# A change to a kernel

A Trainium2 kernel in raw Bass. Each change is traced through the code before it is run; then its result is given, and at the end why.

## The inputs

From the reference program:

~~~python
D_MODEL = 1024
BATCH = 1
SEQ = 1024
DEPTH = 1
DEC_BATCH = 8
DEC_SEQ = 16
PAST_LEN = 512
CHUNK = 64
RMS_EPS = 1e-6
L2_EPS = 1e-6
A_HEADS = 8
A_HEAD_DIM = 64
A_WIDTH = A_HEADS * A_HEAD_DIM
A_PREV_CHUNKS = 8
A_REACH = A_PREV_CHUNKS * CHUNK
A_BAND = A_REACH + CHUNK
MAX_REL = 128
B_HEADS = 4
B_DK = 128
B_DV = 128
B_KW = B_HEADS * B_DK
B_VW = B_HEADS * B_DV
B_CONV_CH = 2 * B_KW + B_VW
CONV_WIDTH = 4
D_FF = 4 * D_MODEL
IN_SPLIT_SIZES = (A_WIDTH, A_WIDTH, A_WIDTH, B_CONV_CH, B_VW, B_HEADS, B_HEADS, D_MODEL, D_MODEL)
IN_COLS = sum(IN_SPLIT_SIZES)
kernel_name = "hybrid_chunkband_attn_gated_deltanet_step"
_drawn_inputs = setup_inputs
def setup_inputs(seed: int = 0) -> dict:
    key = jax.random.key(seed)
    ks = jax.random.split(key, 24)
    f32 = jnp.float32
    cache_len = min(A_REACH, PAST_LEN)
    def nrm(k, shape, scale):
        return jax.random.normal(k, shape, f32) * scale
    def gain(k, shape):
        return 1.0 + 0.02 * jax.random.normal(k, shape, f32)
    return {
        'x_prompt': nrm(ks[0], (BATCH, SEQ, D_MODEL), 1.0),
        'x_sample': nrm(ks[1], (DEC_BATCH, DEC_SEQ, D_MODEL), 1.0),
        'cache_attn_k': nrm(ks[2], (DEPTH, DEC_BATCH, cache_len, A_HEADS, A_HEAD_DIM), 1.0),
        'cache_attn_v': nrm(ks[3], (DEPTH, DEC_BATCH, cache_len, A_HEADS, A_HEAD_DIM), 1.0),
        'state_conv': nrm(ks[4], (DEPTH, DEC_BATCH, CONV_WIDTH - 1, B_CONV_CH), 1.0),
        'state_delta': nrm(ks[5], (DEPTH, DEC_BATCH, B_HEADS, B_DK, B_DV), B_DK ** -0.5),
        'norm_mix_pre': gain(ks[6], (DEPTH, D_MODEL)),
        'w_in': nrm(ks[7], (DEPTH, D_MODEL, IN_COLS), D_MODEL ** -0.5),
        'rel_bias': nrm(ks[8], (DEPTH, A_HEADS, 2 * MAX_REL + 1), 0.2),
        'conv_w': nrm(ks[9], (DEPTH, CONV_WIDTH, B_CONV_CH), CONV_WIDTH ** -0.5),
        'a_log': jnp.log(jax.random.uniform(ks[10], (DEPTH, B_HEADS), f32, 1.0, 16.0)),
        'dt_bias': nrm(ks[11], (DEPTH, B_HEADS), 0.1),
        'delta_norm_w': gain(ks[12], (DEPTH, B_DV)),
        'w_proj_a': nrm(ks[13], (DEPTH, A_WIDTH, D_MODEL), A_WIDTH ** -0.5),
        'w_proj_b': nrm(ks[14], (DEPTH, B_VW, D_MODEL), B_VW ** -0.5),
        'w_out': nrm(ks[15], (DEPTH, D_MODEL, D_MODEL), D_MODEL ** -0.5),
        'norm_mix_post': gain(ks[16], (DEPTH, D_MODEL)),
        'norm_mlp_pre': gain(ks[17], (DEPTH, D_MODEL)),
        'w_up': nrm(ks[18], (DEPTH, D_MODEL, D_FF), D_MODEL ** -0.5),
        'w_down': nrm(ks[19], (DEPTH, D_FF, D_MODEL), D_FF ** -0.5),
        'norm_mlp_post': gain(ks[20], (DEPTH, D_MODEL)),
    }
def setup_inputs(seed=0):
    import zlib
    import numpy as np
    out = dict(_drawn_inputs(seed))
    spreads = {}
    factors = {'dt_bias': 3.915,
     'delta_norm_w': 37.28,
     'norm_mix_post': 10.265,
     'norm_mlp_pre': 37.399,
     'norm_mlp_post': 64.425,
     'rel_bias': 6.114,
     'cache_attn_k': 3.377}
    for name, (base, spread) in spreads.items():
        noise = np.random.default_rng([zlib.crc32(name.encode()), seed]).standard_normal(out[name].shape)
        drawn = base * np.exp(spread * noise) if base else spread * noise
        out[name] = __import__('jax').numpy.asarray(drawn.astype(out[name].dtype))
    for name, factor in factors.items():
        out[name] = (out[name] * factor).astype(out[name].dtype)
    return out
~~~

## The kernel

This version passes the check below. Parts that the changes do not touch are left out, as marked.

~~~python
import math
from contextlib import ExitStack
import concourse.bass as bass
from concourse import mybir
ALU = mybir.AluOpType
ACT = mybir.ActivationFunctionType
AX = mybir.AxisListType
F32 = mybir.dt.float32
F32R = mybir.dt.float32r
P = 128
D = 1024
DC = D // P
TP = 1024
NB, TS = 8, 16
T = TP + NB * TS
NT = T // P
NPT = TP // P
TG, NTG = 384, T // 384
# ... lines 19 to 26 left out
FF = 4 * D
# ... lines 28 to 35 left out
SLAB = 4 * DC * P
# ... lines 37 to 43 left out
def sems(env, tag, *names):
    made = [env.nc.alloc_semaphore(name=f"{tag}_{n}") for n in names]
    env.sems += made
    return made
# ... lines 48 to 50 left out
    env.sems = []
def weight_pipe(env, tag, memory):
    w = Env()
    w.raw, w.hi, w.lo = memory
    w.landed = sems(env, tag, *[f"w_landed{i}" for i in range(WRING)])
    w.hi_made, w.lo_made, w.prod = sems(env, tag, "w_hi_made", "w_lo_made", "prod")
# ... lines 57 to 63 left out
def split_hi(act, w, i, s, last=None):
# ... lines 65 to 84 left out
    squared, rooted, inv, diag_made, turned, gained, hi_made, lo_even, lo_odd, const, st_turned, st_copied, vec, gain_in = sems(
        env, "n", "squared", "rooted", "inv", "diag_made", "turned", "gained", "hi_made", "lo_even", "lo_odd",
        "const", "st_turned", "st_copied", "vec", "gain_in")
# ... lines 88 to 114 left out
        def split(act, g):
            act.wait_ge(gained, g + 1)
            act.activation(out_of(env.x_hi, g), h[:, g % HRING, :, :], ACT.Copy).then_inc(hi_made, 1)
# ... lines 118 to 272 left out
        env.proj_sent = ([(sem, 16 * count(len(ORDER), "out")) for sem in sent]
                         + [(sem, 16 * count(len(ORDER), "conv", "z")) for sem in y_sent])
        prod = w.prod
        wab, ab_land = env.wab, env.ab_land
        at = env.arena
# ... lines 278 to 301 left out
        NM, NE = 9, 10
        SKIP = S1 - S0
        sprod, sev, usum, uhi_made, ulo_made, x_dve, x_act = sems(
            env, "i", "seven_products", "seven_read", "w_sums", "w_sums_hi", "w_sums_lo", "x_sums_dve", "x_sums_act")
        at = (nc.sbuf_base + 31) // 32 * 32
        def low(name, shape):
            nonlocal at
            t, plain_ = (nc.alloc_sbuf_tensor_at(name + tag, shape, dt, offset=at)[:, :, :] for tag, dt in (("", F32R), ("_sum", F32)))
            at += 4 * math.prod(shape[1:])
            return t, plain_
        G0, G1, G2 = (slice(g * TG, (g + 1) * TG) for g in range(NTG))
        H0, H1 = slice(0, DC // 2), slice(DC // 2, DC)
# ... lines 314 to 321 left out
        X = {1: x_part["11"], 2: x_part["21"], 3: x_part["22"], 4: T_[4], 5: T_[1], 6: T_[2], 7: T_[3]}
        TSUM = {3: (x_part["22"], x_part["12"], ALU.subtract), 1: (x_part["12"], x_part["11"], ALU.subtract),
                2: (T_[3], x_part["11"], ALU.add), 4: (T_[2], x_part["21"], ALU.subtract)}
        U, U_sum = {}, {}
# ... lines 326 to 329 left out
        USUM = {7: (w11, w21, ALU.subtract), 5: (w21, w22, ALU.add), 6: (U_sum[5], w11, ALU.subtract),
                3: (w12, U_sum[6], ALU.subtract)}
        UORDER = (7, 5, 6, 3)
        PORDER = ("a", 1, 2, "b", 4, 6, 7, 5, 3)
        assert at <= nc.sbuf_usable_end
        at = env.arena + 2 * 4 * T
# ... lines 336 to 405 left out
            def x_sum_hi(k):
                act.wait_ge(x_dve, X_TOTAL[k])
                act.activation(T_[k][0], T_sum[k][1], ACT.Copy).then_inc(x_act, 1)
# ... lines 409 to 580 left out
                def m(k):
                    return bank[k][:, 0:TG]
# ... lines 583 to 686 left out
            def bank_free(i, k):
                first = {2: 1, "b": 2, 4: 3, 6: 4, 7: 5, 5: 6}
                last = {"a": 1, 1: 2, 2: 5, "b": 10}
                if k == 3:
                    pe.wait_ge(*read(i, 3))
                elif i > S0:
                    if k in last:
                        pe.wait_ge(*read(i - 1, last[k]))
                elif k in first:
                    pe.wait_ge(free, CREDIT + 6 * (S0 - 1) + first[k])
# ... lines 697 to 735 left out
    s_made, s_edge, s_read, s_part, p_made, p_scaled = sems(
        env, "a", "s_made", "s_edge", "s_read", "s_part", "p_made", "p_scaled")
# ... lines 738 to 761 left out
        late = env.c_at + 4 * CC * 256
# ... lines 763 to 794 left out
        def group(u):
            return 5 * (u // STEP) + u % STEP // 2
# ... lines 797 to 1175 left out
def stage_delta(env):
# ... lines 1177 to 1193 left out
        at = 0 if len(ns) == 4 or g + 1 == NG else 2
# ... lines 1195 to 1225 left out
        for g, mine in enumerate(GROUPS):
# ... lines 1227 to 1230 left out
        last = GROUPS[-1]
# ... lines 1232 to 1236 left out
        kind, n, s = item
# ... lines 1238 to 1251 left out
        for kind in ("grp", "prep", "scan", "heads", "fin"):
# ... lines 1253 to 1255 left out
    sem = {}
    for eng, what in (("pe", "products"), ("act", "moved"), ("dve", "combined"), ("pool", "masked")):
        for kind in ("grp", "prep", "scan", "heads", "fin"):
# ... lines 1259 to 1276 left out
    with ExitStack() as c:
        def sb(name, shape):
            return c.enter_context(nc.sbuf_tensor("d_" + name, shape, F32))
        def at(name, shape, offset):
            return nc.alloc_sbuf_tensor_at("d_" + name, shape, F32, offset=offset)
        C = [env.c0, at("c1", [P, CC, 4 * L], env.c_at + 4 * CC * 4 * L)]
# ... lines 1283 to 1292 left out
        X = [sb(f"x{i}", [P, 2, L]) for i in range(4)]
# ... lines 1294 to 1299 left out
        WU = [sb(f"wu{i}", [P, 512]) for i in range(8)]
# ... lines 1301 to 1318 left out
        B = [c.enter_context(nc.psum_tensor(f"d_B{i}", [P, 512], F32)) for i in range(8)]
# ... lines 1320 to 1560 left out
        def _(dve):
# ... lines 1562 to 1576 left out
            for item in SCHED:
# ... lines 1578 to 1580 left out
                if kind == "grp":
# ... lines 1582 to 1589 left out
                    else:
                        wait(dve, "act", *item)
                        cols = Z7[:, 256:256 + 4 * len(mine)].rearrange("p (c k q) -> p c k q", k=2, q=2)
# ... lines 1593 to 1683 left out
                else:
                    mine = GROUPS[n]
# ... lines 1686 to 1708 left out
        def _(pe):
# ... lines 1710 to 1716 left out
            for item in SCHED:
# ... lines 1718 to 1720 left out
                if kind == "grp":
                    mine = GROUPS[n]
# ... lines 1723 to 1725 left out
                    if s == "decay":
                        wait(pe, "pool", *item)
                        parts = ((0, 2, 1), (2, 4, 0)) if n == 0 else ((0, len(mine), 0),)
# ... lines 1729 to 1807 left out
                elif kind == "scan":
# ... lines 1809 to 1823 left out
                    elif s == "write":
                        wait(pe, "dve", "scan", n, "read")
                        wait(pe, "dve", "prep", n, "turn")
                        for x, p in XP:
                            dst = Z0[:, 256 + p * P:256 + p * P + P] if x else Z2[:, p * P:p * P + P]
# ... lines 1829 to 1866 left out
                else:
                    i = int(s[4])
                    mine = GROUPS[n]
# ... lines 1870 to 1874 left out
                            ins = pe.transpose(Z7[:, a:a + P], o[n % 2][:, 2 * i + cc, p, :], env.ident[:, :])
# ... lines 1876 to 1882 stand in the diff
              ("u", 1, 1)])
    for j in range(NP_):
        SLABS += [("d", j, 0), ("d", j, 1)]
        if j + 2 < NP_:
            SLABS += [("u", j + 2, 0), ("u", j + 2, 1)]
    slab = {key: n for n, key in enumerate(SLABS)}
    landing = {}
    total = [0, 0]
    for n, key in enumerate(SLABS):
# ... lines 1892 to 1902 stand in the diff
    g_in = sems(env, "t", *[f"gates_landed{i}" for i in range(G4)])
    sig, m_prod, m_free, m_scaled, m_sum, mh_made, ml_made = sems(
        env, "t", "sigmoids", "merge_products", "merge_free", "merge_scaled", "merge_sum", "merged_hi", "merged_lo")
    gain_in, gmlp_in, gout_in = sems(env, "t", "gain_landed", "gain_mlp_landed", "gain_out_landed")
    x_in = sems(env, "t", *[f"x_landed{i}" for i in range(XS)])
    r_out = sems(env, "t", *[f"resid_sent{i}" for i in range(XS)])
    o_prod, y0_made, sq0, base, sq1, root1, inv1, y_made, r_made, sq2, root2, inv2, h_made, turned, h_hi, h_lo = sems(
        env, "t", "o_products", "y0_made", "y0_squared", "y0_mean", "y1_squared", "root1", "inv1", "y_made",
# ... lines 1911 to 1916 stand in the diff
    with ExitStack() as c:
        where = env.tail_at
        def at(name, shape, dt=F32, offset=None):
            nonlocal where
            o = where if offset is None else offset
            if offset is None:
                where += (4 * math.prod(shape[1:]) + 31) // 32 * 32
            return nc.alloc_sbuf_tensor_at("t_" + name, shape, dt, offset=o)
# ... lines 1925 to 1927 left out
        xt = [at(f"x{i}", [P, D], offset=env.arena + 4 * (NT * 512 + i * D)) for i in range(XS)]
        acc = at("acc", [P, NT, D], offset=env.arena)
        HI = where
        xhi = at("act_hi", [P, DC, T], F32R)
# ... lines 1932 to 1944 stand in the diff
        tmp = [at(f"y{i}", [P, D], offset=GT + i * SLAB) for i in range(TS3)]
        W0 = where
        w0 = [[at(f"w0_{kind}{i}", [P, 2, 512], F32R, offset=W0 + (2 * i + k) * SLAB) for i in range(3)]
              for k, kind in enumerate(("hi", "lo"))]
# ... lines 1949 to 1960 stand in the diff
        hi0, lo0 = env.hi0, env.lo0
        B = [c.enter_context(nc.psum_tensor(f"t_B{i}", [P, 512], F32)) for i in range(8)]
        block = c.enter_context(nc.Block())
        def flat(t):
            return t[:, :, :].rearrange("p a b -> p (a b)")
        def made_in(key):
            if key[0] == "m":
                return ((hi0, lo0), (hi1, lo1))[key[1] % 2]
            if key[0] == "w":
                i = key[1]
                if i == 3:
                    return hi0, lo0
                return (w0[0][i], w0[1][i]) if i < 3 else (w1[0][i - 4], w1[1][i - 4])
            if key[0] == "u":
                return wm[0][key[2]], wm[1][key[2]]
            if key[1] == NP_ - 1:
                return wm[0][key[2]], wm[1][key[2]]
            return (wm[0][2], wm[1][2]) if key[2] == 0 else (hi0, lo0)
        MSTEP = [(m, g) for m in range(DC) for g in range(NTG)]
# ... lines 1980 to 1989 stand in the diff
            w_down = I["w_down"].rearrange("l (k p) n -> (l k) p n", p=P)
            w_out = I["w_out"].rearrange("l (c p) n -> p (l c) n", p=P)
            def load(n):
# ... lines 1993 to 1998 stand in the diff
                        sp.dma_start(dst[:, 4 * k:4 * k + 4, :], I[name].rearrange("l (c p) n -> p (l c) n", p=P)[
                            :, :, tile(key[1])]).then_inc(sem, 16)
                elif key[0] == "w":
                    half, i = divmod(key[1], 4)
# ... lines 2003 to 2011 stand in the diff
                    sp.wait_ge(ml_made, i - G4 + 1)
                row = (NSLAB[0] + m) * P
                for k in range(2):
                    sp.dma_start(gate[i % G4][:, k, :], env.proj[row + k * D:row + k * D + P, group(g)]
# ... lines 2016 to 2041 left out
            for n in (16, 17):
                load(n)
            for t in range(NT):
                sp.wait_ge(r_made, t + 1)
# ... lines 2046 to 2056 stand in the diff
                             ).then_inc(r_in[i], 16)
            yp = O_["y_prompt"].rearrange("a (t p) d -> (a t) p d", p=P)
# ... lines 2059 to 2062 left out
            for half in range(2):
                cols = slice(512 * half, 512 * half + 512)
                sp.wait_ge(out_dve, half + 1)
                sp.dma_start(ys[:, cols], acc[:, NT - 1, cols]).then_inc(sent, 16)
            sp.wait_ge(sent, 16 * (NT + 1))
        @block.gpsimd
        def _(pool):
            def split(n):
# ... lines 2071 to 2077 stand in the diff
                pool.tensor_tensor(ml[:, m, group(g)], gate[i % G4][:, 0, :], mh[:, m, group(g)].bitcast(F32),
                                   ALU.subtract).then_inc(ml_made, 1)
            for i in range(NM):
# ... lines 2081 to 2092 left out
            split(16)
            residual(1)
            split(17)
# ... lines 2096 to 2122 stand in the diff
                pool.tensor_tensor(acc[:, t, :], acc[:, t, :], rin[:, t, :], ALU.add).then_inc(out_pool, 1)
        @block.scalar
        def _(act):
            def split(n):
                key = SLABS[n]
                act.wait_ge(land[n % 2], landing[n]) if n > 1 else None
                if key[0] == "m" and key[1] >= 2:
                    act.wait_ge(m_prod, 3 * (key[1] - 1))
                elif key == ("w", 3):
# ... lines 2132 to 2144 stand in the diff
                    for cc in range(4):
                        act.activation(xhi[:, cc, group(0)], both[:, cc, group(0)], ACT.Copy).then_inc(act_hi, 1)
# ... lines 2147 to 2190 left out
            def first(t):
# ... lines 2192 to 2206 left out
            def h_high(t):
                act.wait_ge(turned, t + 1)
                for half in range(2):
                    act.activation(mh[:, 4 * half:4 * half + 4, tile(t)],
                                   B[1 + 2 * (t % 2) + half][:, :].rearrange("p (c m) -> p c m", m=P), ACT.Copy
                                   ).then_inc(h_hi, 1)
            for t in range(NT):
# ... lines 2214 to 2216 left out
                if t >= 2:
# ... lines 2218 to 2259 stand in the diff
                act.wait_ge(sq3, t + 1)
# ... lines 2261 to 2267 stand in the diff
            act.wait_ge(base3, 1)
            root(ss1[:, t:t + 1], rs1[:, t:t + 1], 1.0 / D, ssb[:, t:t + 1], root3)
        @block.vector
        def _(dve):
# ... lines 2272 to 2297 left out
            def first(t):
# ... lines 2299 to 2332 left out
            def finish(t):
                dve.wait_ge(root3, t + 1)
                dve.reciprocal(rs1[:, t:t + 1], rs1[:, t:t + 1]).then_inc(inv3, 1)
                dve.wait_ge(inv3, t + 1)
                if t == 0:
                    dve.wait_ge(gout_in, 16)
                dve.scalar_tensor_tensor(out=acc[:, t, :], in0=acc[:, t, :], scalar=rs1[:, t:t + 1], in1=gain3[:, :],
# ... lines 2340 to 2371 stand in the diff
            dve.wait_ge(gained3, 2)
            dve.wait_ge(r_in[2], 16)
            for half in range(2):
                cols = slice(512 * half, 512 * half + 512)
                dve.scalar_tensor_tensor(out=acc[:, NT - 1, cols], in0=tmp[0][:, cols], scalar=rs1[:, NT - 1:NT],
                                         in1=rin[:, NT - 1, cols], op0=ALU.mult, op1=ALU.add).then_inc(out_dve, 1)
        @block.tensor
        def _(pe):
            for i, (m, g) in enumerate(MSTEP):
# ... lines 2381 to 2384 left out
                h, lo = made_in(("m", m))
# ... lines 2386 to 2408 left out
            for o in range(2 * NT):
# ... lines 2410 to 2423 left out
                for cc in range(DC):
                    h, lo = (flat(x) for x in made_in(("w", 4 * half + cc // 2)))
# ... lines 2426 to 2428 left out
                        n += 1
# ... lines 2430 to 2504 stand in the diff
        env = Env()
        env.nc, env.inp, env.out, env.sems = nc, inp, out, []
        def sb(name, shape, dt=F32, c=ctx):
            return c.enter_context(nc.sbuf_tensor(name, shape, dt))
        env.ident = sb("ident", [P, P])
        env.eps = sb("eps", [P, 1])
        env.gains = sb("gains", [P, 1, DC])
        env.proj = nc.dram_tensor("proj", [sum(NSLAB) * P, T], F32).ap()
        env.resid = nc.dram_tensor("resid", [NT, P, D], F32).ap()
        env.arena = (nc.sbuf_base + 31) // 32 * 32
        env.both = sb("oa_ob", [P, DC, T])
        env.oa, env.ob = env.both[:, 0:4, :], env.both[:, 4:8, :]
        env.ob_at = env.arena + DC * T // 2 * 4
        env.tail_at = env.arena + DC * T * 4
        top = nc.sbuf_usable_end // 32 * 32 - 4 * SLAB
        env.raw = [nc.alloc_sbuf_tensor_at(f"t_raw{i}", [P, DC, P], F32, offset=top + i * SLAB) for i in range(2)]
        env.hi0, env.lo0 = (nc.alloc_sbuf_tensor_at(f"t_{kind}0", [P, DC, P], F32R, offset=top + (2 + i) * SLAB)
                            for i, kind in enumerate(("hi", "lo")))
        env.top = top
        with ExitStack() as mix:
# ... lines 2525 to 2543 left out
            with ExitStack() as qkv:
                with ExitStack() as xc:
# ... lines 2546 to 2553 left out
                    env.q, env.k, env.v = (
                        qkv.enter_context(nc.sbuf_tensor(n, [P, 4, T], F32, side="right")) for n in ("q", "k", "v"))
# ... lines 2556 to 2584 left out
~~~

## The check

Each version is built for the chip and then run in the instruction-level simulator with its race detector on. The run must end, and the outputs must be finite and agree with the reference within bounds. A version can fail by a data race, a semaphore race, a deadlock, NaN or inf, wrong values, a read of memory that it has not written, or a refusal by the build. The simulator fills memory that was never written with NaN and refuses most reads of bytes that still belong to an earlier tile. The race detector takes semaphore waits and drains, with what follows from them, as order. Queue order serves between TensorE's matmuls and transposes, except in the row-tile case below; on another engine it does not order a compute instruction's write after an earlier compute instruction's read, whatever the distance. It also counts as data races, when nothing orders them, two engines on one PSUM bank and 32-partition quadrant, reads included; two matmuls from different row tiles of one tiling mode into one bank and quadrant; and two Pool instructions in which different Q7 cores both read or both write the same 16 partitions, the cores being counted from each operand's start partition. A wait on an engine's compute instruction covers its earlier compute instructions. Most reads of SBUF or PSUM bytes last written under another tensor's name are refused, padding included.

## Change 1, to the kernel above

~~~diff
--- before.py
+++ after.py
@@ -1876,7 +1876,11 @@
                 did("pe", last if kind == "grp" else ins, item)
 def stage_tail(env):
     nc, I, O_ = env.nc, env.inp, env.out
-    NP_, ND = FF // (2 * P), 2 * NT
+    NH = FF // (2 * P)
+    NP_, ND = 2 * NH, 2 * NT
+    NT0 = TG // P
+    PORDER, UORDER = (1, 2, 4, 6, 3, 7, 5), (7, 5, 6, 3)
+    NM, NE = len(PORDER), 8
     G4, XS, TS3 = 4, 4, 3
     SLABS = ([("m", 0), ("m", 1), ("w", 0), ("m", 2), ("w", 1), ("m", 3), ("w", 2), ("m", 4), ("m", 5), ("m", 6),
               ("m", 7), ("w", 3), ("w", 4), ("w", 5), ("w", 6), ("w", 7), ("u", 0, 0), ("u", 0, 1), ("u", 1, 0),
@@ -1892,11 +1896,17 @@
         if n >= 2:
             total[n % 2] += 32 if key[0] == "m" else 16
         landing[n] = total[n % 2]
-    ups = [(0, 0, 0), (0, 0, 1), (0, 1, 0), (0, 1, 1), (0, 0, 2), (0, 1, 2)]
-    ups += [(j, a, g) for j in range(1, NP_) for a in range(2) for g in range(NTG)]
-    up_no = {key: e for e, key in enumerate(ups)}
-    def ups_done(j, a):
-        return 1 + max(up_no[j, a, g] for g in range(NTG))
+    hiddens = [(q, a, 0) for q in range(NH) for a in range(2)]
+    hiddens += [(q, a, g) for q in range(NH, NP_) for a, g in ((0, 1), (1, 2), (1, 1), (0, 2))]
+    hidden_no = {key: e for e, key in enumerate(hiddens)}
+    READ = {(0, 1): 3, (1, 2): 6, (1, 1): 7, (0, 2): 8}
+    def downs(q):
+        return range(2 * NT0) if q < NH else range(2 * NT0, ND)
+    def down_no(q, d):
+        q = min(q, NP_ - 2)
+        return 2 * NT0 * q + d if q < NH else 2 * NT0 * NH + (ND - 2 * NT0) * (q - NH) + d - 2 * NT0
+    def downs_until(q):
+        return down_no(q, downs(q)[0])
     land = sems(env, "t", "slab_landed0", "slab_landed1")
     hi_made, lo_made = sems(env, "t", "slab_hi", "slab_lo")
     act_hi, act_lo = sems(env, "t", "act_hi", "act_lo")
@@ -1911,6 +1921,8 @@
         "resid_made", "resid_squared", "root2", "inv2", "h_made", "h_turned", "h_hi", "h_lo")
     up_made, up_read, f_sq, f_hi_made, f_lo_made, down_made, added = sems(
         env, "t", "up_made", "up_read", "f_squared", "f_hi", "f_lo", "down_made", "added")
+    p_made, p_read, usum, uhi_made, ulo_made, x_dve, x_act = sems(
+        env, "t", "seven_products", "seven_read", "w_sums", "w_sums_hi", "w_sums_lo", "x_sums_dve", "x_sums_act")
     r_in = sems(env, "t", *[f"resid_landed{i}" for i in range(NTG)])
     sq3, root3, inv3, y3_made, out_pool, out_dve, sent, base3, gained3 = sems(
         env, "t", "acc_squared", "root3", "inv3", "y3_made", "out_pool", "out_dve", "sent", "last_mean", "last_gained")
@@ -1932,13 +1944,18 @@
         w1 = [[at(f"w1_{kind}{i}", [P, 2, 512], F32R, offset=HI + (2 * i + k) * SLAB) for i in range(4)]
               for k, kind in enumerate(("hi", "lo"))]
         gain1 = at("gain1", [P, D], offset=HI + 4 * DC * T - SLAB)
-        f_hi, f_lo = ([[at(f"f_{kind}{par}{a}", [P, T], F32R, offset=HI + 4 * T * (4 * par + 2 * k + a))
+        FW = T - TG
+        f_hi, f_lo = ([[at(f"f_{kind}{par}{a}", [P, FW], F32R, offset=HI + 4 * FW * (4 * par + 2 * k + a))
                         for a in range(2)] for par in range(2)] for k, kind in enumerate(("hi", "lo")))
+        t2, t2_sum = ([at(f"t2_{kind}{tag}", [P, DC // 2, TG], dt, offset=HI + 32 * FW + 2 * DC * TG * k)[:, :, :]
+                       for k, kind in enumerate(("hi", "lo"))] for tag, dt in (("", F32R), ("_sum", F32)))
         MH = where
         mh = at("merged_hi", [P, DC, T], F32R)
+        mh_sum = at("merged_hi_sum", [P, DC, T], offset=MH)
         rin = at("resid_in", [P, NT, D], offset=MH)
         ML = where
         ml = at("merged_lo", [P, DC, T], F32R)
+        ml_sum = at("merged_lo_sum", [P, DC, T], offset=ML)
         gain3 = at("gain3", [P, D], offset=ML)
         GT = where
         gate = [at(f"gates{i}", [P, 2, TG]) for i in range(G4)]
@@ -1949,12 +1966,33 @@
         wm = [[at(f"wm_{kind}{i}", [P, DC, P], F32R, offset=W0 + (2 * i + k) * SLAB) for i in range(3)]
               for k, kind in enumerate(("hi", "lo"))]
         where += 6 * SLAB
+        where_hi1 = where
         hi1 = at("hi1", [P, DC, P], F32R)
         gain2 = at("gain2", [P, D], offset=where - SLAB)
         lo1 = at("lo1", [P, DC, P], F32R)
         junk = at("junk", [P, D], offset=where - SLAB)
         f = [at(f"f{i}", [P, TG]) for i in range(2)]
         stat = at("stat", [P, 6, NT])
+        U, U_sum = {}, {}
+        for i, k in enumerate(UORDER):
+            o = GT + i * SLAB if i < 3 else where_hi1
+            U[k] = [at(f"u{k}_{kind}", [P, DC // 2, P], F32R, offset=o + n * SLAB // 2)[:, :, :] for n, kind in enumerate(("hi", "lo"))]
+            U_sum[k] = at(f"u{k}_sum", [P, DC // 2, P], offset=o + SLAB // 2)[:, :, :]
+        more = [at(f"f{2 + i}", [P, TG], offset=where_hi1 + SLAB + 4 * TG * i) for i in range(2)]
+        up_sum = {(0, 1): f[0], (1, 1): f[1], (0, 2): more[0], (1, 2): more[1]}
+        H0, H1 = slice(0, DC // 2), slice(DC // 2, DC)
+        G0, G1, G2 = (slice(g * TG, (g + 1) * TG) for g in range(NTG))
+        def views(hi, lo, h, g):
+            return [x[:, h, g] for x in (hi, lo)]
+        x11, x12, x21, x22 = (views(mh, ml, h, g) for h, g in ((H0, G1), (H0, G2), (H1, G1), (H1, G2)))
+        X = {1: x11, 2: x21, 3: x22, 4: x12, 6: t2, 7: views(mh, ml, H0, G0), 5: views(mh, ml, H1, G0)}
+        X_sum = {4: views(mh_sum, ml_sum, H0, G2), 6: t2_sum, 7: views(mh_sum, ml_sum, H0, G0), 5: views(mh_sum, ml_sum, H1, G0)}
+        TSUM = {6: ((x22, x12, ALU.subtract), (None, x11, ALU.add)), 4: ((t2, x21, ALU.subtract),),
+                7: ((t2, x11, ALU.subtract),), 5: ((x22, t2, ALU.subtract),)}
+        EARLY = [(6, 0, 0), (6, 0, 1), (6, 1, 0), (6, 1, 1), (6, "sum"), (6, "lo"), (4, 0, 0), (4, 0, 1), (4, "sum"), (4, "lo")]
+        LATE = [(7, 0, 0), (7, 0, 1), (7, "sum"), (5, 0, 0), (5, 0, 1), (7, "lo"), (5, "sum"), (5, "lo")]
+        T_STEPS = EARLY + LATE
+        T_READY = {k: T_STEPS.index((k, "lo")) + 1 for k in X_sum}
         assert where <= env.top, (where, env.top)
         ss0, ssb, ss1, rs1, ss2, rs2 = (stat[:, i, :] for i in range(6))
         raw = env.raw
@@ -1980,10 +2018,21 @@
         NM = len(MSTEP)
         SPLIT_AT = {1: 2, 3: 3, 4: 4, 6: 5, 7: 6, 9: 7, 12: 8, 15: 9, 18: 10, 21: 11}
         bank_o = (B[6], B[7], B[0])
+        bank_p = {1: 5, 2: 6, 4: 7, 6: 5, 3: 4, 7: 6, 5: 5}
+        T_AT = {6: 2 + EARLY.index((6, "sum")), 4: 2 + EARLY.index((4, "sum"))}
         def group(g):
             return slice(g * TG, (g + 1) * TG)
         def tile(t):
             return slice(t * P, (t + 1) * P)
+        def up_half(key, x):
+            return x[:, H1, :] if key[0] == "u" and key[1] >= NH and key[2] else x[:, :, :]
+        def product(q, k):
+            return p_made, NM * (q - NH) + PORDER.index(k) + 1
+        def part_read(q, e):
+            return p_read, NE * (q - NH) + e
+        def hidden_part(x, key):
+            q, a, g = key
+            return x[q % 2][a][:, 0:TG] if q < NH else x[q % 2][a][:, (g - 1) * TG:g * TG]
         @block.sync
         def _(sp):
             w_up = I["w_up"].rearrange("l (c p) n -> p (l c) n", p=P)
@@ -1993,6 +2042,8 @@
                 key = SLABS[n]
                 if n >= 3:
                     sp.wait_ge(lo_made, n - 2)
+                if key[0] == "d" and key[1] + 1 >= NH:
+                    sp.wait_ge(usum, 4 * (min(key[1] + 1, NP_ - 1) - NH + 1))
                 dst, sem = raw[n % 2], land[n % 2]
                 if key[0] == "m":
                     for k, name in enumerate(("w_proj_a", "w_proj_b")):
@@ -2003,9 +2054,9 @@
                     sp.dma_start(flat(dst).rearrange("p (c n) -> p c n", n=512),
                                  w_out[:, 2 * i:2 * i + 2, half * 512:half * 512 + 512]).then_inc(sem, 16)
                 elif key[0] == "u":
-                    sp.dma_start(dst[:, :, :], w_up[:, :, tile(2 * key[1] + key[2])]).then_inc(sem, 16)
+                    sp.dma_start(dst[:, :, :], w_up[:, :, tile(2 * (key[1] % NH) + key[2])]).then_inc(sem, 16)
                 else:
-                    sp.dma_start(flat(dst), w_down[2 * key[1] + key[2]]).then_inc(sem, 16)
+                    sp.dma_start(flat(dst), w_down[2 * (key[1] % NH) + key[2]]).then_inc(sem, 16)
             def gates(i):
                 m, g = MSTEP[i]
                 if i >= G4:
@@ -2046,11 +2097,13 @@
                 sp.dma_start(env.resid[t], xt[t % XS][:, :]).then_inc(r_out[t % XS], 16)
                 if t >= 1 and t - 1 + XS < NT:
                     load_x(t - 1 + XS)
-            for n in range(18, len(SLABS)):
+                if t in (5, 6):
+                    load(t + 13)
+            for n in range(20, len(SLABS)):
                 load(n)
             for i in range(XS):
                 sp.wait_ge(r_out[i], 16 * len(range(i, NT, XS)))
-            sp.wait_ge(up_made, len(ups))
+            sp.wait_ge(p_made, NM * (NP_ - NH))
             sp.dma_start(gain3[:, :], I["norm_mlp_post"].to_broadcast([P, D])).then_inc(gout_in, 16)
             for i in range(NTG):
                 sp.dma_start(rin[:, 3 * i:3 * i + 3, :], env.resid[3 * i:3 * i + 3].rearrange("t p d -> p t d")
@@ -2071,7 +2124,8 @@
                 key = SLABS[n]
                 h, lo = made_in(key)
                 pool.wait_ge(hi_made, n)
-                pool.tensor_tensor(flat(lo), flat(raw[n % 2]), flat(h).bitcast(F32), ALU.subtract).then_inc(lo_made, 1)
+                pool.tensor_tensor(up_half(key, lo), up_half(key, raw[n % 2]), up_half(key, h).bitcast(F32), ALU.subtract
+                                   ).then_inc(lo_made, 1)
             def merged_low(i):
                 m, g = MSTEP[i]
                 pool.wait_ge(mh_made, i + 1)
@@ -2096,27 +2150,52 @@
             for t in range(2, NT):
                 residual(t)
             def hidden(key):
-                e = up_no[key]
-                j, a, g = key
+                e = hidden_no[key]
+                x = f[e % 2] if key[0] < NH else up_sum[key[1:]]
                 pool.wait_ge(f_hi_made, e + 1)
-                pool.tensor_tensor(f_lo[j % 2][a][:, group(g)], f[e % 2][:, :], f_hi[j % 2][a][:, group(g)].bitcast(F32),
-                                   ALU.subtract).then_inc(f_lo_made, 1)
-            for e in range(5):
-                hidden(ups[e])
-            split(slab["u", 1, 0])
-            hidden(ups[5])
-            split(slab["u", 1, 1])
-            for j in range(NP_ - 1):
+                pool.tensor_tensor(hidden_part(f_lo, key), x[:, :], hidden_part(f_hi, key).bitcast(F32), ALU.subtract
+                                   ).then_inc(f_lo_made, 1)
+            wa, wb = raw
+            USUM = {7: (wa[:, H0, :], wb[:, H0, :], ALU.subtract), 5: (wb[:, H0, :], wb[:, H1, :], ALU.add),
+                    6: (U_sum[5], wa[:, H0, :], ALU.subtract), 3: (wa[:, H1, :], U_sum[6], ALU.subtract)}
+            def w_sums(q):
+                for e, k in enumerate(UORDER):
+                    if q > NH:
+                        pool.wait_ge(*product(q - 1, k))
+                    if k in (6, 3):
+                        pool.wait_ge(usum, 4 * (q - NH) + e)
+                    one, two, op = USUM[k]
+                    pool.tensor_tensor(U_sum[k], one, two, op).then_inc(usum, 1)
+            def w_sums_lo(q):
+                for e, k in enumerate(UORDER):
+                    pool.wait_ge(uhi_made, 4 * (q - NH) + e + 1)
+                    pool.tensor_tensor(U[k][1], U_sum[k], U[k][0].bitcast(F32), ALU.subtract).then_inc(ulo_made, 1)
+            for a in range(2):
+                hidden((0, a, 0))
+                split(slab["u", 1, a])
+            for a in range(2):
+                hidden((1, a, 0))
+            for q in range(NP_ - 1):
                 for a in range(2):
-                    split(slab["d", j, a])
+                    split(slab["d", q, a])
+                if q + 1 < NH:
+                    for a in range(2):
+                        if q:
+                            hidden((q + 1, a, 0))
+                        split(slab["u", q + 2, a])
+                    if q + 2 == NH:
+                        w_sums(q + 2)
+                        w_sums_lo(q + 2)
+                    continue
                 for a in range(2):
-                    if j + 1 < NP_:
-                        for g in range(NTG):
-                            hidden((j + 1, a, g))
-                    if j + 2 < NP_:
-                        split(slab["u", j + 2, a])
-                    elif j + 2 == NP_:
-                        split(slab["d", NP_ - 1, a])
+                    split(slab["u" if q + 2 < NP_ else "d", min(q + 2, NP_ - 1), a])
+                hidden((q + 1, 0, 1))
+                if q + 2 < NP_:
+                    w_sums(q + 2)
+                for a, g in ((1, 2), (1, 1), (0, 2)):
+                    hidden((q + 1, a, g))
+                if q + 2 < NP_:
+                    w_sums_lo(q + 2)
             for t in range(NT - 1):
                 pool.wait_ge(r_in[t // 3], 16)
                 pool.wait_ge(y3_made, t + 1)
@@ -2132,13 +2211,15 @@
                     act.wait_ge(m_prod, 3 * 7)
                 elif key[0] == "w" and key[1] >= 4:
                     act.wait_ge(m_prod, NM)
+                elif key[0] == "u" and key[1] <= NH:
+                    act.wait_ge(*((up_made, 2 * key[1] - 1 + key[2]) if key[1] else (o_prod, NT)))
                 elif key[0] == "u":
-                    act.wait_ge(*((up_made, ups_done(key[1] - 1, key[2])) if key[1] else (o_prod, NT)))
+                    act.wait_ge(*product(key[1] - 1, (2, 4)[key[2]]))
                 elif key[0] == "d" and key[1] == NP_ - 1:
-                    act.wait_ge(up_made, ups_done(NP_ - 1, key[2]))
+                    act.wait_ge(*product(key[1], (2, 4)[key[2]]))
                 elif key[0] == "d" and key[1]:
-                    act.wait_ge(down_made, ND * key[1])
-                act.activation(flat(made_in(key)[0]), flat(raw[n % 2]), ACT.Copy).then_inc(hi_made, 1)
+                    act.wait_ge(down_made, downs_until(key[1]))
+                act.activation(up_half(key, made_in(key)[0]), up_half(key, raw[n % 2]), ACT.Copy).then_inc(hi_made, 1)
             def piece(n):
                 g, k = divmod(n, 2)
                 if n == 0:
@@ -2218,42 +2299,64 @@
                     h_high(t - 2)
             second(NT - 1)
             def hidden(key):
-                e = up_no[key]
-                j, a, g = key
-                x = f[e % 2]
-                act.wait_ge(up_made, e + 1)
-                if e >= 2:
-                    act.wait_ge(f_lo_made, e - 1)
-                act.activation(x[:, :], B[5 + e % 3][:, 0:TG], ACT.Relu).then_inc(up_read, 1)
+                e = hidden_no[key]
+                if key[0] < NH:
+                    src, x = B[5 + e % 3][:, 0:TG], f[e % 2]
+                    act.wait_ge(up_made, e + 1)
+                    if e >= 2:
+                        act.wait_ge(f_lo_made, e - 1)
+                else:
+                    x = up_sum[key[1:]]
+                    src = x[:, :]
+                    act.wait_ge(*part_read(key[0], READ[key[1:]]))
+                act.activation(x[:, :], src, ACT.Relu).then_inc(up_read, 1)
                 act.wait_ge(up_read, e + 1)
                 act.activation(x[:, :], x[:, :], ACT.Square).then_inc(f_sq, 1)
                 act.wait_ge(f_sq, e + 1)
-                act.activation(f_hi[j % 2][a][:, group(g)], x[:, :], ACT.Copy).then_inc(f_hi_made, 1)
-            hidden(ups[0])
+                act.activation(hidden_part(f_hi, key), x[:, :], ACT.Copy).then_inc(f_hi_made, 1)
+            def x_sum_hi(k):
+                act.wait_ge(x_dve, T_STEPS.index((k, "sum")) + 1)
+                act.activation(X[k][0], X_sum[k][1], ACT.Copy).then_inc(x_act, 1)
+            def w_sums_hi(q):
+                for e, k in enumerate(UORDER):
+                    act.wait_ge(usum, 4 * (q - NH) + e + 1)
+                    act.activation(U[k][0], U_sum[k], ACT.Copy).then_inc(uhi_made, 1)
+            hidden((0, 0, 0))
+            split(slab["u", 1, 0])
             h_high(NT - 2)
-            hidden(ups[1])
-            hidden(ups[2])
+            hidden((0, 1, 0))
+            split(slab["u", 1, 1])
+            hidden((1, 0, 0))
             h_high(NT - 1)
-            hidden(ups[3])
-            hidden(ups[4])
-            split(slab["u", 1, 0])
-            hidden(ups[5])
-            split(slab["u", 1, 1])
-            for j in range(NP_ - 1):
+            hidden((1, 1, 0))
+            for q in range(NP_ - 1):
                 for a in range(2):
-                    split(slab["d", j, a])
+                    split(slab["d", q, a])
+                if q + 1 < NH:
+                    for a in range(2):
+                        if q:
+                            hidden((q + 1, a, 0))
+                        split(slab["u", q + 2, a])
+                    if q == T_AT[6] + 1:
+                        x_sum_hi(6)
+                    if q == T_AT[4] + 1:
+                        x_sum_hi(4)
+                    if q + 2 == NH:
+                        w_sums_hi(q + 2)
+                        x_sum_hi(7)
+                        x_sum_hi(5)
+                    continue
                 for a in range(2):
-                    if j + 1 < NP_:
-                        for g in range(NTG):
-                            hidden((j + 1, a, g))
-                    if j + 2 < NP_:
-                        split(slab["u", j + 2, a])
-                    elif j + 2 == NP_:
-                        split(slab["d", NP_ - 1, a])
+                    split(slab["u" if q + 2 < NP_ else "d", min(q + 2, NP_ - 1), a])
+                for a, g in ((0, 1), (1, 2), (1, 1), (0, 2)):
+                    hidden((q + 1, a, g))
+                if q + 2 < NP_:
+                    w_sums_hi(q + 2)
             for t in range(NT - 1):
-                act.wait_ge(added, ND * (NP_ - 2) + 2 * t + 2)
+                act.wait_ge(added, down_no(NP_ - 2, 2 * t + 1) + 1 if t >= NT0 else downs_until(NH))
                 if t == 0:
                     act.wait_ge(sq2, NT)
+                    act.wait_ge(f_lo_made, len(hiddens))
                 else:
                     act.wait_ge(sq3, t)
                 square(acc[:, t, :], D, ss0[:, t:t + 1], sq3)
@@ -2261,7 +2364,7 @@
                 root(ss0[:, t:t + 1], rs1[:, t:t + 1], 1.0 / D, env.eps[:, 0:1], root3)
             t = NT - 1
             for half, total in enumerate((ss0, ss1)):
-                act.wait_ge(added, ND * (NP_ - 2) + 2 * t + half + 1)
+                act.wait_ge(added, down_no(NP_ - 2, 2 * t + half) + 1)
                 act.wait_ge(sq3, t + half)
                 square(acc[:, t, 512 * half:512 * half + 512], 512, total[:, t:t + 1], sq3)
             act.wait_ge(sq3, NT + 1)
@@ -2340,32 +2443,90 @@
                                          op0=ALU.mult, op1=ALU.mult).then_inc(y3_made, 1)
             def last_gained(half):
                 cols = slice(512 * half, 512 * half + 512)
-                dve.wait_ge(added, ND * (NP_ - 1) - 1 + half)
+                dve.wait_ge(added, down_no(NP_ - 2, ND - 2 + half) + 1)
                 dve.tensor_tensor(tmp[0][:, cols], acc[:, NT - 1, cols], gain3[:, cols], ALU.mult).then_inc(gained3, 1)
-            for j in range(NP_ - 1):
-                if j == 0:
+            steps = 0
+            def x_step(k, *what):
+                nonlocal steps
+                hi, lo = X_sum[k]
+                if steps:
+                    dve.wait_ge(x_dve, steps)
+                if what == ("sum",):
+                    ins = dve.tensor_tensor(lo, hi, lo, ALU.add)
+                elif what == ("lo",):
+                    dve.wait_ge(x_act, (6, 4, 7, 5).index(k) + 1)
+                    ins = dve.tensor_tensor(X[k][1], lo, X[k][0].bitcast(F32), ALU.subtract)
+                else:
+                    term, n = what
+                    one, two, op = TSUM[k][term]
+                    first_ = X_sum[k][n] if one is None else one[n].bitcast(F32)
+                    ins = dve.tensor_tensor(X_sum[k][n], first_, two[n].bitcast(F32), op)
+                ins.then_inc(x_dve, 1)
+                steps += 1
+            def parts(q):
+                def m(k):
+                    return B[bank_p[k]][:, 0:TG]
+                c11, c12, c21, c22 = (up_sum[a, g][:, :] for a in range(2) for g in (1, 2))
+                dve.wait_ge(f_lo_made, hidden_no[q, 0, 1])
+                dve.wait_ge(*product(q, 1))
+                dve.tensor_copy(c11, m(1)).then_inc(p_read, 1)
+                dve.wait_ge(*product(q, 6))
+                dve.wait_ge(*part_read(q, 1))
+                dve.tensor_tensor(c12, c11, m(6), ALU.add).then_inc(p_read, 1)
+                dve.wait_ge(*part_read(q, 2))
+                dve.tensor_tensor(c11, c11, m(2), ALU.add).then_inc(p_read, 1)
+                dve.wait_ge(*product(q, 7))
+                dve.tensor_tensor(c21, c12, m(7), ALU.add).then_inc(p_read, 1)
+                dve.wait_ge(*part_read(q, 4))
+                dve.tensor_tensor(c12, c12, m(3), ALU.add).then_inc(p_read, 1)
+                dve.wait_ge(*product(q, 5))
+                dve.tensor_tensor(c22, c21, m(5), ALU.add).then_inc(p_read, 1)
+                dve.wait_ge(*part_read(q, 6))
+                dve.tensor_tensor(c21, c21, m(4), ALU.subtract).then_inc(p_read, 1)
+                dve.tensor_tensor(c12, c12, m(5), ALU.add).then_inc(p_read, 1)
+            early, late = list(EARLY), list(LATE)
+            for q in range(NP_ - 1):
+                if q == 0:
                     for i in range(XS):
                         dve.wait_ge(r_out[i], 16 * len(range(i, NT, XS)))
                     dve.wait_ge(h_made, NT)
                     dve.wait_ge(sq2, NT)
-                else:
-                    dve.wait_ge(added, ND * j)
-                for d in range(ND):
+                if q + 1 >= NH:
+                    parts(q + 1)
+                if q:
+                    dve.wait_ge(added, downs_until(q))
+                if q == 2:
+                    dve.wait_ge(h_hi, 2 * NT)
+                    dve.wait_ge(h_lo, 2 * NT)
+                    dve.wait_ge(y_made, 2 * NT)
+                    dve.wait_ge(o_prod, 2 * NT)
+                if q == NH - 2:
+                    dve.wait_ge(up_made, 2 * NH)
+                for d in downs(q):
                     t, half = divmod(d, 2)
+                    e = down_no(q, d)
                     a = acc[:, t, 512 * half:512 * half + 512]
-                    dve.wait_ge(down_made, ND * j + d + 1)
-                    if j == 0:
-                        dve.tensor_copy(a, B[(ND * j + d) % 4][:, :]).then_inc(added, 1)
+                    dve.wait_ge(down_made, e + 1)
+                    if q in (0, NH):
+                        dve.tensor_copy(a, B[e % 4][:, :]).then_inc(added, 1)
                     else:
-                        dve.tensor_tensor(a, a, B[(ND * j + d) % 4][:, :], ALU.add).then_inc(added, 1)
-                    if j == NP_ - 2 and half == 0 and t:
-                        finish(t - 1)
-                    if j == NP_ - 2 and t == NT - 1:
+                        dve.tensor_tensor(a, a, B[e % 4][:, :], ALU.add).then_inc(added, 1)
+                    if q == NH - 2 and late:
+                        x_step(*late.pop(0))
+                    if q == NP_ - 2 and half == 0:
+                        for done in {3: (0, 1), 4: (2, 3)}.get(t, (t - 1,)):
+                            finish(done)
+                    if q == NP_ - 2 and t == NT - 1:
                         last_gained(half)
                         if half == 0:
                             dve.wait_ge(sq3, NT)
                             dve.tensor_scalar(ssb[:, t:t + 1], ss0[:, t:t + 1], 1.0 / D, EPS, ALU.mult, ALU.add
                                               ).then_inc(base3, 1)
+                if 2 <= q < NH - 2 and early:
+                    x_step(*early.pop(0))
+                if q == NH - 2:
+                    while late:
+                        x_step(*late.pop(0))
             dve.wait_ge(root3, NT)
             dve.reciprocal(rs1[:, NT - 1:NT], rs1[:, NT - 1:NT]).then_inc(inv3, 1)
             dve.wait_ge(inv3, NT)
@@ -2430,75 +2591,102 @@
                 last.then_inc(o_prod, 1)
                 if half and t >= 2:
                     turn(t - 2)
-            def up(key):
-                e = up_no[key]
-                j, a, g = key
-                if j == 0:
-                    pe.wait_ge(lo_made, slab["u", 0, a])
-                    if a == 0:
-                        pe.wait_ge(h_lo, 6 * g + 6)
-                    if e in (1, 2):
-                        pe.wait_ge(y_made, 2 * (5 + e) + 1)
-                elif g == 0:
-                    pe.wait_ge(lo_made, slab["u", j, a])
+            def up(q, a):
+                e = 2 * q + a
+                pe.wait_ge(lo_made, slab["u", q, a])
+                if q == a == 0:
+                    pe.wait_ge(h_lo, 2 * NT0)
+                if e in (1, 2):
+                    pe.wait_ge(y_made, 2 * (5 + e) + 1)
                 if e >= 3:
                     pe.wait_ge(up_read, e - 2)
                 n = 0
                 for cc in range(DC):
                     for p_, q_ in ((wm[1][a], mh), (wm[0][a], ml), (wm[0][a], mh)):
-                        last = pe.matmul(B[5 + e % 3][:, 0:TG], p_[:, cc, :], q_[:, cc, group(g)],
+                        last = pe.matmul(B[5 + e % 3][:, 0:TG], p_[:, cc, :], q_[:, cc, G0],
                                          start=n == 0, stop=n == 3 * DC - 1)
                         n += 1
                 last.then_inc(up_made, 1)
-            def row_pair(i, d, first, last):
+            def up_parts(q):
+                if q == NH:
+                    pe.wait_ge(up_read, 2 * NH)
+                else:
+                    pe.wait_ge(*part_read(q - 1, NE))
+                for k in PORDER:
+                    if k in (1, 4):
+                        pe.wait_ge(lo_made, slab["u", q, 0 if k == 1 else 1])
+                    if k in UORDER:
+                        pe.wait_ge(ulo_made, 4 * (q - NH) + UORDER.index(k) + 1)
+                    if k in T_READY and q == NH:
+                        pe.wait_ge(x_dve, T_READY[k])
+                    if k in (6, 7, 5):
+                        pe.wait_ge(*part_read(q, {6: 1, 7: 3, 5: 2}[k]))
+                    if k in UORDER:
+                        w_hi, w_lo = U[k]
+                    else:
+                        w_hi, w_lo = (wm[x][k == 4][:, H0 if k == 1 else H1, :] for x in range(2))
+                    n = 0
+                    for cc in range(DC // 2):
+                        for p_, q_ in ((w_lo, X[k][0]), (w_hi, X[k][1]), (w_hi, X[k][0])):
+                            last = pe.matmul(B[bank_p[k]][:, 0:TG], p_[:, cc, :], q_[:, cc, :],
+                                             start=n == 0, stop=n == 3 * DC // 2 - 1)
+                            n += 1
+                    last.then_inc(p_made, 1)
+            def row_pair(q, d, first, last):
                 t, half = divmod(d, 2)
                 cols = slice(512 * half, 512 * half + 512)
+                mine = tile(t if q < NH else t - NT0)
                 n = 0
                 for a in range(2):
-                    h, lo = (flat(x) for x in made_in(("d", i, a)))
-                    for p_, q_ in ((f_lo[i % 2][a], h), (f_hi[i % 2][a], lo), (f_hi[i % 2][a], h)):
-                        done = pe.matmul(B[(ND * min(i, NP_ - 2) + d) % 4][:, :], p_[:, tile(t)], q_[:, cols],
+                    h, lo = (flat(x) for x in made_in(("d", q, a)))
+                    for p_, q_ in ((f_lo[q % 2][a], h), (f_hi[q % 2][a], lo), (f_hi[q % 2][a], h)):
+                        done = pe.matmul(B[down_no(q, d) % 4][:, :], p_[:, mine], q_[:, cols],
                                          start=first and n == 0, stop=last and n == 5)
                         n += 1
                 return done
-            def bank_free(j, d):
-                if ND * j + d >= 4:
-                    pe.wait_ge(added, ND * j + d - 3)
-            def down(j):
-                pe.wait_ge(lo_made, slab["d", j, 1])
-                pe.wait_ge(f_lo_made, 6 * j + 6)
-                for d in range(ND):
-                    if j == 0 and d == 0:
+            def bank_free(q, d):
+                if down_no(q, d) >= 4:
+                    pe.wait_ge(added, down_no(q, d) - 3)
+            def made(q):
+                return len([key for key in hiddens if key[0] <= q])
+            def down(q):
+                pe.wait_ge(lo_made, slab["d", q, 1])
+                pe.wait_ge(f_lo_made, made(q))
+                for d in downs(q):
+                    if q == 0 and d == 0:
                         pe.wait_ge(h_lo, 2 * NT)
                         pe.wait_ge(y_made, 2 * NT)
-                    bank_free(j, d)
-                    row_pair(j, d, True, True).then_inc(down_made, 1)
+                    bank_free(q, d)
+                    row_pair(q, d, True, True).then_inc(down_made, 1)
             def down_last():
-                j = NP_ - 2
-                pe.wait_ge(lo_made, slab["d", j, 1])
-                for d in range(4):
-                    bank_free(j, d)
-                    row_pair(j, d, True, False)
-                pe.wait_ge(lo_made, slab["d", j + 1, 1])
-                pe.wait_ge(f_lo_made, 6 * NP_)
-                for d in range(ND):
-                    if d >= 4:
-                        bank_free(j, d)
-                        row_pair(j, d, True, False)
-                    row_pair(j + 1, d, False, True).then_inc(down_made, 1)
-            up(ups[0])
+                q = NP_ - 2
+                ds = downs(q)
+                pe.wait_ge(lo_made, slab["d", q, 1])
+                pe.wait_ge(f_lo_made, made(q))
+                for d in ds[:4]:
+                    bank_free(q, d)
+                    row_pair(q, d, True, False)
+                pe.wait_ge(lo_made, slab["d", q + 1, 1])
+                pe.wait_ge(f_lo_made, made(q + 1))
+                for i, d in enumerate(ds):
+                    if i >= 4:
+                        bank_free(q, d)
+                        row_pair(q, d, True, False)
+                    row_pair(q + 1, d, False, True).then_inc(down_made, 1)
+            up(0, 0)
             turn(NT - 2)
-            up(ups[1])
-            up(ups[2])
+            up(0, 1)
+            up(1, 0)
             turn(NT - 1)
-            for e in range(3, 6):
-                up(ups[e])
-            for j in range(NP_ - 1):
-                for a in range(2):
-                    for g in range(NTG):
-                        up((j + 1, a, g))
-                if j < NP_ - 2:
-                    down(j)
+            up(1, 1)
+            for q in range(NP_ - 1):
+                if q + 1 >= NH:
+                    up_parts(q + 1)
+                elif q:
+                    for a in range(2):
+                        up(q + 1, a)
+                if q < NP_ - 2:
+                    down(q)
             down_last()
 def build(nc, inp, out):
     with ExitStack() as ctx:
~~~

### Trace

1. The diff, in order.
 - Constants: NH = 16, NP_ = 32, NT0 = 3. Groups 1 and 2 go through seven products in passes 16..31. Group 0 uses plain `up` in passes 0..15.
 - Numbering: `hiddens`, `READ`, `downs`, `down_no` replace `ups`.
 - Semaphores: p_made, p_read, usum, uhi_made, ulo_made, x_dve, x_act.
 - Memory: f_hi/f_lo shrink to FW = 768 columns. t2 follows them, mh_sum/ml_sum alias mh/ml, U/U_sum sit on GT and hi1, and `more` sits on lo1/junk.
 - Tables: X, X_sum, TSUM, EARLY, LATE, `bank_p` on banks 4..7.
 - Sync: u and d slabs are loaded twice (`% NH`). The d loads wait on usum, and slabs 18 and 19 load early.
 - Pool: `up_half` splits, `w_sums`, `w_sums_lo`, new loop.
 - Scalar: new waits, `x_sum_hi`, `w_sums_hi`.
 - Vector: `x_step`, `parts`, new accumulation loop.
 - Tensor: `up`, `up_parts`, `row_pair`, `down`, `down_last`.

2. Algebra. With A11 = wa H0, A12 = wa H1, A21 = wb H0, A22 = wb H1, the weight sums are 7: A11−A21, 5: A21+A22, 6: sum5−A11, 3: A12−sum6. The x sums are T2 = x22−x12+x11, T4 = T2−x21, T3 = T2−x11, T1 = x22−T2. `parts` gives c11 = P1+P2, c12 = P1+P6+P5+P3, c21 = P1+P6+P7−P4, c22 = P1+P6+P7+P5. That is the correct seven-product scheme. Slab ("u",0,0) is number 16, so half a always lies in raw[a], as USUM assumes.

3. Memory. f_hi/f_lo take 32·768 = 24576 bytes from HI, and t2 takes 2·6144 = 12288. Together they are 36864 = 4·8·1152, the size of xhi. `more` needs 3072 of the 4096 bytes of lo1. gain1 overlaps the end of t2, and the first x step at q = 2 follows `dve.wait_ge(y_made, 2 * NT)` and `dve.wait_ge(o_prod, 2 * NT)`.

4. Names. The sums are written as X_sum and read as X_sum by ACT (`X_sum[k][1]`). The "lo" step then writes X[k][1]. PE reads X[k] only after both parts were rewritten under mh/ml or t2 names. Step (6,1,·) reads `X_sum[k][n]`, its own name. U behaves likewise: U_sum is read before U[k][1] replaces it.

5. x steps. `if steps: dve.wait_ge(x_dve, steps)` orders each step after the previous one, so x12 is not overwritten before step (6,0,·) has read it. EARLY has 10 steps on q = 2..11. T_AT gives 6 and 10, and ACT copies at q = 7 and 11 before the "lo" steps there. LATE overwrites group 0 at q = 14 after `dve.wait_ge(up_made, 2 * NH)`, 32 products, which includes up(15,·). The 8 late steps fit: six in the down loop, two in the trailing while.

6. Product banks. P1 uses bank 5, P2 6, P4 7, P6 5, P3 4, P7 6, P5 5. PE waits for p_read 1 before P6, 3 before P7 and 2 before P5, matching the reads of m(1), m(2) and m(6). m(4) and m(3) are alone in banks 7 and 4. The next pass waits for part_read(q−1, 8). Banks 0..3 serve the downs through bank_free. No collision.

7. `parts` on VectorE. Does c11 get overwritten while c12 = c11 + m6 still reads it? `dve.wait_ge(*part_read(q, 2))` closes that. The reads of c12 by e = 4 and of c21 by e = 6 are covered by waits for 4 and 6. Each instruction has one PSUM input. ACT's READ table 3, 6, 7, 8 matches the last writes of c11, c22, c21, c12.

8. Raw slabs. A load of ("d", j) replaces u(j+1) in raw. For j = 15 it waits usum ≥ 4·(16−16+1) = 4, so all four sums have read raw. Pool issues w_sums(16) at q = 14, before the split of d15, so no cycle forms. w_sums(17) waits for products 7, 5, 6, 3 of pass 16, which need neither d16 nor u18.

9. Pool's weight sums, first trip q = 16. Issue order on Pool is: sum7, sum5, wait usum ≥ 2, sum6 (reads U_sum[5]), wait usum ≥ 3, sum3 (reads U_sum[6]), then w_sums_lo.
 U[k][1] occupies the bytes of U_sum[k] (`o + SLAB // 2` for both). So low parts 5 and 6 each overwrite a sum that another sum reads.

10. Low part 5 overwrites U_sum[5], read by sum6. Before sum3 Pool already waited usum ≥ 3, which is sum6's completion, so this pair is ordered.

11. Low part 6 overwrites U_sum[6], read by sum3 through `3: (wa[:, H1, :], U_sum[6], ALU.subtract)`. What orders them? The wait before low 6 is uhi_made ≥ 4·0+2+1 = 3. ACT's third increment follows `act.wait_ge(usum, 3)`, that is, sum6. sum3 is the fourth usum increment. The waits before low 7 and low 5 are uhi_made ≥ 1 and 2, weaker still. Only low 3 waits for uhi_made ≥ 4, and it is issued after low 6. No Pool wait between sum3 and low 6 reaches usum 4.

12. Could queue order close it? The two are Pool instructions on the same partitions, and under the stated detector queue order on Pool does not order a write after an earlier read. The Trainium skill's GPSIMD page also says consecutive Pool instructions are not a barrier between Q7 cores. It does describe one core finishing its own share before starting the next, so the chip would probably give right values. Between two Pool compute instructions the detector takes as order only waits and drains, with what follows from them.

13. A later trip, q = 17. Between w_sums and w_sums_lo stand three `hidden` calls, which wait on f_hi_made. ACT makes those in hidden(16,·), issued before w_sums_hi(17), so no usum wait for the sums of pass 17 is behind them. The base is 4, low 6 waits for uhi_made ≥ 7, and ACT asks usum ≥ 7, whereas sum3 is the eighth. The same gap repeats.

14. Remaining places. The split of u17 waits for product(16, 2 or 4), the last readers of wm's halves. f_hi reuse is held by the down_made wait in the d split. In the tail, `finish` at t = 3 and 4 takes tiles 0, 1 and 2, 3, and t = 5..8 take t−1; every tile 0..7 is finished once. gain3 and rin land after p_made 7·16 = 112. Nothing further turned up.

15. Weighing. Values come out right and no wait cycle appears. The one opening is the write of U[6][1] at q = 16 over U_sum[6], which sum3 has read with no wait between. It is there on every schedule and comes first at pass 16. How the left-out code treats its like-named sums is not printed. The forecast is a data race on Pool.

Verdict before the run: it fails with a data race (chance of passing: 33 in 100).

### Result

The version deadlocked.

~~~text
DeadlockException: Deadlock detected!
simulate(): machine quiescent with 47 timeline(s) still parked — deadlock:
  core 0 I-13303: parked on SemWait { wait: SyncWait { sync_type: semaphore, id: 103, ant_name: Some("t_slab_lo"), wait_mode: sem_ge_imm, wait_value: Some(86), wait_reg: None }, receive_overhead_ns: 0 }
  core 0 I-13826: parked on SemWait { wait: SyncWait { sync_type: semaphore, id: 102, ant_name: Some("t_slab_hi"), wait_mode: sem_ge_imm, wait_value: Some(86), wait_reg: None }, receive_overhead_ns: 35 }
  core 0 I-15115: parked on SemWait { wait: SyncWait { sync_type: semaphore, id: 151, ant_name: Some("t_seven_products"), wait_mode: sem_ge_imm, wait_value: Some(26), wait_reg: None }, receive_overhead_ns: 8 }
  core 0 I-16396: parked on SemWait { wait: SyncWait { sync_type: semaphore, id: 151, ant_name: Some("t_seven_products"), wait_mode: sem_ge_imm, wait_value: Some(25), wait_reg: None }, receive_overhead_ns: 7 }
[cut]
~~~

## Trying a fix

Two waits on t_seven_products ask for 25 and 26. `product` multiplies by `NM`. The diff sets `NM, NE = len(PORDER), 8`, so 7, but the older `NM = len(MSTEP)` further down rebinds it to 8 · 3 = 24. The closures run afterwards and use 24: `product(17, 1)` is 25 and `product(17, 2)` is 26, where 8 and 9 are meant. Passes 16 and 17 can give only 14. VectorE parks in `parts(17)` and ScalarE before splitting ("u", 18, 0), which is slab 86. Pool then waits for t_slab_hi 86, and the load of slab 88 for t_slab_lo 86. The rest of the message is cut. A repair needs a name of its own, because `m_prod` waits need 24; the wait before `gain3` has the same slip. Step 11's unordered overwrite of `U_sum[6]` also stands; a wait for all four sums closes it.

~~~diff
--- before.py
+++ after.py
@@ -1881,5 +1881,5 @@
     NT0 = TG // P
     PORDER, UORDER = (1, 2, 4, 6, 3, 7, 5), (7, 5, 6, 3)
-    NM, NE = len(PORDER), 8
+    NSEVEN, NE = len(PORDER), 8
     G4, XS, TS3 = 4, 4, 3
     SLABS = ([("m", 0), ("m", 1), ("w", 0), ("m", 2), ("w", 1), ("m", 3), ("w", 2), ("m", 4), ("m", 5), ("m", 6),
@@ -2028,5 +2028,5 @@
             return x[:, H1, :] if key[0] == "u" and key[1] >= NH and key[2] else x[:, :, :]
         def product(q, k):
-            return p_made, NM * (q - NH) + PORDER.index(k) + 1
+            return p_made, NSEVEN * (q - NH) + PORDER.index(k) + 1
         def part_read(q, e):
             return p_read, NE * (q - NH) + e
@@ -2104,5 +2104,5 @@
             for i in range(XS):
                 sp.wait_ge(r_out[i], 16 * len(range(i, NT, XS)))
-            sp.wait_ge(p_made, NM * (NP_ - NH))
+            sp.wait_ge(p_made, NSEVEN * (NP_ - NH))
             sp.dma_start(gain3[:, :], I["norm_mlp_post"].to_broadcast([P, D])).then_inc(gout_in, 16)
             for i in range(NTG):
@@ -2168,4 +2168,5 @@
                     pool.tensor_tensor(U_sum[k], one, two, op).then_inc(usum, 1)
             def w_sums_lo(q):
+                pool.wait_ge(usum, 4 * (q - NH + 1))
                 for e, k in enumerate(UORDER):
                     pool.wait_ge(uhi_made, 4 * (q - NH) + e + 1)
~~~

With 7 per pass the counts match the increments: pass 17 asks for 8 to 14, and the wait before `gain3` asks for 112, the exact total. The waits on `m_prod` keep 24. The added `usum` wait asks only for sums Pool has already issued, so it cannot close a cycle. Passes 18 to 31 and the tail have not run yet, and a hidden race or ordering fault there is the main risk; the traced waits look complete. Chance of passing: 77 in 100.

The patched version passed the check.

The run confirms that the counts now match; the patched version was not run on a chip. The patch cures the deadlock and keeps the change. Its added `usum` wait was not tested alone, and no run reported a race there: it adds order, holding low 7 until sum3 has finished. "Passes 16 and 17 can give only 14" is a ceiling; the count stops at 10, as product 6 of pass 17 waits for `part_read(17, 1)`.

## Why change 1 failed

A Python closure reads a name of its enclosing function when it is called, not when it is defined. Before the change `stage_tail` had no `product`, and its printed closures used `NM` only for the merge count, so 24 was right. At q = 16 the factor is 0 and hides the slip. The wait before `gain3` asked for 24·16 = 384. A chip would hang too: its engines also wait on semaphore values that nothing produces (not run).

The trace in hindsight. Step 14 fails first: "gain3 and rin land after p_made 7·16 = 112" takes `NM` as 7 without searching for another assignment, though `NM = len(MSTEP)` is printed as context in the diff. Step 8 names pass 16's products without evaluating `product` past q = 16. Step 14 checked the split of u17 but not of u18. Step 15's "no wait cycle appears" rested on those.

The race of steps 11 to 13 and 15 was not reported, although the failing run had made pass 16's low parts before it parked in pass 17. So the forecast that the check meets it first at pass 16 is not borne out. The printed lines show no wait between sum3 and low 6, and why no race was reported is not shown. The patched version adds such a wait, so its pass does not settle the point. Step 12's reading, each core finishing its share in order, makes chip harm unlikely; that is not run.

To carry over. When a change introduces a constant into a long function whose nested functions use it later, search the rest of the function for another binding of that name. Evaluate semaphore thresholds on the second trip, where the multiplier is no longer zero.
